# A change to a kernel

A Trainium2 kernel in Tile. Each change is traced through the code before it is run; then its result is given, and at the end why.

## The inputs

From the reference program:

~~~python
D_MODEL = 2048
BATCH = 1
SEQ = 256
DEPTH = 1
HEAD_DIM = 128
ATTN_WIDTH = D_MODEL // 2
ATTN_HEADS = ATTN_WIDTH // HEAD_DIM
CONV_WIDTH = D_MODEL - ATTN_WIDTH
CONV_GROUPS = CONV_WIDTH // HEAD_DIM
MIX_WIDTH = ATTN_WIDTH + CONV_WIDTH
IN_WIDTH = 3 * ATTN_WIDTH + 2 * CONV_WIDTH
DILATED_PATTERNS = ((128, 1), (512, 4), (2048, 16))
CONV_KERNEL = 31
D_FF = 5632
ROPE_THETA = 10000.0
NORM_EPS = 1e-6
N_MOD = 9
MASK_VALUE = -1e30
kernel_name = "hybrid_dilated_attn_conformer_conv_macaron"
_first_inputs = setup_inputs
_narrow_inputs = setup_inputs
~~~

The reference program's inputs, by name, type and shape:

~~~text
x: float32 [1, 256, 2048]
c: float32 [1, 2048]
w_ada: float32 [1, 2048, 18432]
b_ada: float32 [1, 18432]
ffn1_pre_g: float32 [1, 2048]
ffn1_w_gate: float32 [1, 2048, 5632]
ffn1_w_up: float32 [1, 2048, 5632]
ffn1_w_down: float32 [1, 5632, 2048]
ffn1_post_g: float32 [1, 2048]
mix_pre_g: float32 [1, 2048]
w_in: float32 [1, 2048, 5120]
conv_w: float32 [1, 31, 1024]
conv_b: float32 [1, 1024]
conv_ln_g: float32 [1, 1024]
conv_ln_b: float32 [1, 1024]
attn_out_g: float32 [1, 1024]
conv_out_g: float32 [1, 1024]
w_out: float32 [1, 2048, 2048]
mix_post_g: float32 [1, 2048]
ffn2_pre_g: float32 [1, 2048]
ffn2_w_gate: float32 [1, 2048, 5632]
ffn2_w_up: float32 [1, 2048, 5632]
ffn2_w_down: float32 [1, 5632, 2048]
ffn2_post_g: float32 [1, 2048]
~~~

## The kernel

This version passes the check below.

~~~python
from contextlib import ExitStack
import numpy as np
import concourse.bass as bass
import concourse.tile as tile
from concourse import mybir
from concourse._compat import with_exitstack
F32 = mybir.dt.float32
F32R = mybir.dt.float32r
AF = mybir.ActivationFunctionType
ALU = mybir.AluOpType
AX = mybir.AxisListType
PSUM = bass.MemoryType.PSUM
P = 128
D = 2048
S = 256
NT = S // P
F = 5632
NK = D // P
BLK = 512
HD = 128
HEADS = 8
HB = 4
AW = 1024
CW = 1024
NCT = CW // P
TAPS = 31
PAD = TAPS // 2
EPS = 1e-6
CH = 2
MW = 1024
HEAD = 4
TAIL = 4
JF = 4
CRATE = 1.8
LRATE = 0.72
MRATE = 0.8
RD = 2
AD = 2
UD = 1
RAW = 7
HILO = 4
SLOT = 4 * (S + 2 * PAD)
STAGES1 = ((0, 4), (4, 8), (8, 12), (12, 16))
STAGES2 = ((0, 4), (4, 10), (10, 16))
@with_exitstack
def encoder_layer(ctx, tc, a, consts, out):
    nc = tc.nc
    keep = ctx.enter_context(tc.tile_pool(name="keep", bufs=1))
    wpool = ctx.enter_context(tc.tile_pool(name="wpool", bufs=HILO))
    mpool = ctx.enter_context(tc.tile_pool(name="mpool", bufs=2))
    work = ctx.enter_context(tc.tile_pool(name="work", bufs=1))
    psum = ctx.enter_context(tc.tile_pool(name="psum", bufs=3 * NT, space=PSUM))
    tpsum = ctx.enter_context(tc.tile_pool(name="tpsum", bufs=2, space=PSUM))
    def f32(t):
        return t.bitcast(F32)
    def tr_ps(name):
        return tpsum.tile([P, 512], F32, tag="tr", name=name)
    def mm_ps(name):
        return [psum.tile([P, BLK], F32, tag="mm", name=f"{name}_t{t}") for t in range(NT)]
    def small(name, n, dt=F32):
        return work.tile([P, n], dt, tag="small", bufs=12, name=name)
    def junk(name):
        return work.tile([P, BLK], F32, tag="junk", name=name)
    lanes = []
    def lane(gen, rate):
        entry = [gen, rate, 0.0]
        lanes.append(entry)
        return entry
    def step(entry):
        try:
            next(entry[0])
        except StopIteration:
            lanes.remove(entry)
    later = []
    def defer(chunks, fn):
        later.append([chunks, fn])
    def tick():
        for entry in list(later):
            entry[0] -= 1
            if entry[0] <= 0:
                later.remove(entry)
                entry[1]()
        for entry in list(lanes):
            entry[2] += entry[1]
            while entry[2] >= 1.0 and entry in lanes:
                entry[2] -= 1.0
                step(entry)
    def drain(entry):
        while entry in lanes:
            step(entry)
    def drain_all():
        for entry in list(lanes):
            drain(entry)
    ident = keep.tile([P, P], F32, name="ident")
    crow = work.tile([NK, P], F32, tag="rows", name="crow")
    nc.scalar.dma_start(crow, a["c"].rearrange("o (j p) -> (o j) p", p=P))
    nc.scalar.dma_start(ident, consts["ident"])
    ones = keep.tile([P, P], F32, name="ones")
    nc.vector.memset(ones, 1.0)
    mhalf = keep.tile([P, 1], F32, name="mhalf")
    nc.vector.memset(mhalf, -0.5)
    cact = keep.tile([P, NK], F32, name="cact")
    ps = tr_ps("ps_c")
    nc.tensor.transpose(ps[:, :NK], crow, ident[:NK, :NK])
    nc.scalar.activation(cact, ps[:, :NK], AF.Silu)
    pcols = {}
    def load_cols(names, i):
        rows = work.tile([P, P], F32, tag="rows", name=f"rows{i}")
        at = 0
        for name in names:
            n = a[name].shape[1] // P
            nc.gpsimd.dma_start(rows[at:at + n, :], a[name].rearrange("o (j p) -> (o j) p", p=P))
            pcols[name] = (at, n, i)
            at += n
        prm = keep.tile([P, sum(a[n].shape[1] for n in names) // P], F32, name=f"prm{i}")
        ps = tr_ps(f"ps_prm{i}")
        nc.tensor.transpose(ps[:, :at], rows[:at, :], ident[:at, :at])
        nc.scalar.copy(prm[:, :at], ps[:, :at])
        pcols[i] = prm
    def pcol(name, j=None):
        o, n, i = pcols[name]
        prm = pcols[i]
        return prm[:, o:o + n] if j is None else prm[:, o + j:o + j + 1]
    x = keep.tile([P, NT, D], F32, name="x")
    w_ada = a["w_ada"]
    b_ada = a["b_ada"]
    def mod_sum(vs, c0, n):
        both = mpool.tile([P, MW], F32, tag="acc", name=f"acc{vs[0]}_{c0}")
        nc.gpsimd.memset(both, 0.0)
        accs = []
        for m, v in enumerate(vs):
            n0 = v * D + c0
            acc = both[:, m * n:(m + 1) * n]
            nc.gpsimd.dma_start(acc[0:1, :], b_ada[0:1, n0:n0 + n])
            accs.append(acc)
        kt = CH * BLK // n
        for j0 in range(0, NK, kt):
            ws = []
            for v in vs:
                n0 = v * D + c0
                raw = wpool.tile([P, CH, BLK], F32, tag="raw", bufs=RAW, name=f"ada{v}_{c0}_{j0}")
                w = raw.rearrange("p a b -> p (a b)").rearrange("p (j n) -> p j n", n=n)
                nc.sync.dma_start(w, w_ada[j0 * P:(j0 + kt) * P, n0:n0 + n].rearrange(
                    "(j p) n -> p j n", p=P))
                ws.append(w)
            for j in range(kt):
                for w, acc in zip(ws, accs):
                    nc.vector.scalar_tensor_tensor(acc, w[:, j, :], cact[:, j0 + j:j0 + j + 1], acc,
                                                   op0=ALU.mult, op1=ALU.add)
            for v in vs:
                yield
        return accs
    def mod_cols(vs, dsts, c0, n):
        accs = yield from mod_sum(vs, c0, n)
        for v, dst, acc in zip(vs, dsts, accs):
            for m in range(0, n, BLK):
                nj = min(BLK, n - m) // P
                ps = tr_ps(f"psc{v}_{c0 + m}")
                for j in range(nj):
                    nc.tensor.transpose(ps[:, j * P:(j + 1) * P], acc[:, m + j * P:m + (j + 1) * P],
                                        ident)
                jk = junk(f"jc{v}_{c0 + m}")
                for j in range(nj):
                    d = (c0 + m) // P + j
                    nc.scalar.activation(jk[:, :P], ps[:, j * P:(j + 1) * P], AF.Copy,
                                         accum_out=dst[:, d:d + 1])
    def affine_tiles(i):
        return (keep.tile([P, NK], F32, name=f"A{i}"), keep.tile([P, NK], F32, name=f"B{i}"))
    def mod_affine(vsh, vsc, gname, A, B, c0, n):
        if 2 * n <= MW:
            yield from mod_cols((vsc, vsh), (A, B), c0, n)
        else:
            yield from mod_cols((vsc,), (A,), c0, n)
            yield from mod_cols((vsh,), (B,), c0, n)
        j0, j1 = c0 // P, (c0 + n) // P
        nc.vector.scalar_tensor_tensor(A[:, j0:j1], A[:, j0:j1], 1.0, pcol(gname)[:, j0:j1],
                                       op0=ALU.add, op1=ALU.mult)
    def mod_gate(v, gname, factor, gc):
        for c0 in range(0, D, MW):
            yield from mod_cols((v,), (gc,), c0, MW)
        nc.vector.scalar_tensor_tensor(gc, gc, factor, pcol(gname), op0=ALU.mult, op1=ALU.mult)
    def gate_tile(gc, i):
        G = [slot(f"a{p}4", [P, NT, BLK], f"G{i}{p}") for p in "hl"]
        for n in range(0, D, BLK):
            ps = tr_ps(f"psg{i}_{n}")
            for j in range(BLK // P):
                g = gc[:, n // P + j:n // P + j + 1]
                nc.tensor.matmul(ps[:, j * P:(j + 1) * P], g.to_broadcast([P, P]), ident,
                                 start=True, stop=True)
            nc.scalar.copy(G[n // MW][:, n % MW // BLK, :], ps)
        return G
    def slot(tag, shape, name, dt=F32):
        n = int(np.prod(shape[1:]))
        t = work.tile([P, SLOT if tag in ("ah5", "al5") else 4 * S], dt, tag=tag, name=name)[:, :n]
        if len(shape) == 3:
            t = t.rearrange("p (a b) -> p a b", b=shape[2])
        elif len(shape) == 4:
            t = t.rearrange("p (a b c) -> p a b c", b=shape[2], c=shape[3])
        return t
    class Parts:
        def __init__(self, base, tag, slots):
            self.base, self.tag, self.hi, self.lo = base, tag, [], []
            for i in slots:
                self.add(i)
        def add(self, i):
            self.put(len(self.hi), f"{self.tag}h{i}", f"{self.tag}l{i}")
        def put(self, n, hi, lo):
            for parts, tag, p in ((self.hi, hi, "h"), (self.lo, lo, "l")):
                parts.extend([None] * (n + 1 - len(parts)))
                parts[n] = slot(tag, [P, 4, S], f"{self.base}{p}{n}", F32R)
        def h(self, k, n=1):
            return self.hi[k // 4][:, k % 4:k % 4 + n, :]
        def l(self, k, n=1):
            return self.lo[k // 4][:, k % 4:k % 4 + n, :]
    def wchunk(w, r0, kt, cols, name):
        raw = wpool.tile([P, CH, BLK], F32, tag="raw", bufs=RAW, name=f"raw_{name}")
        hi = wpool.tile([P, CH, BLK], F32R, tag="hi", name=f"hi_{name}")
        lo = wpool.tile([P, CH, BLK], F32R, tag="lo", name=f"lo_{name}")
        r, h, l = raw[:, :kt, :], hi[:, :kt, :], lo[:, :kt, :]
        n = BLK // len(cols)
        for m, n0 in enumerate(cols):
            nc.sync.dma_start(r[:, :, m * n:(m + 1) * n],
                              w[r0:r0 + kt * P, n0:n0 + n].rearrange("(j p) n -> p j n", p=P))
        nc.scalar.copy(h, r)
        nc.vector.tensor_tensor(l, r, f32(h), op=ALU.subtract)
        return h, l
    class Group:
        def __init__(self, ps, xT, w, k0, nk, n0, name, first=True, last=True, kx=0):
            self.ps, self.xT, self.w, self.k0, self.nk, self.name = ps, xT, w, k0, nk, name
            self.cols = n0 if isinstance(n0, tuple) else (n0,)
            self.first, self.last, self.kx = first, last, kx
            self.chunks = -(-nk // CH)
        def load(self, c):
            kt = min(CH, self.nk - c * CH)
            return wchunk(self.w, (self.k0 + c * CH) * P, kt, self.cols, f"{self.name}_{c}")
        def products(self, c, t, hl):
            ts = slice(t * P, (t + 1) * P)
            o = self.ps[t]
            for j in range(min(CH, self.nk - c * CH)):
                k = c * CH + j
                xh = self.xT.h(self.kx + k)[:, 0, ts]
                xl = self.xT.l(self.kx + k)[:, 0, ts]
                h, l = hl[0][:, j, :], hl[1][:, j, :]
                nc.tensor.matmul(o, xh, h, start=self.first and k == 0, stop=False)
                nc.tensor.matmul(o, xh, l, start=False, stop=False)
                nc.tensor.matmul(o, xl, h, start=False, stop=self.last and k == self.nk - 1)
    def in_step(work):
        hls = [g.load(c) for g, c in work]
        for t in range(NT):
            for (g, c), hl in zip(work, hls):
                g.products(c, t, hl)
        for _ in work:
            tick()
    def group(*args, head=0, tail=0, **kw):
        g = Group(*args, **kw)
        head = min(head, g.chunks - tail)
        mid = range(head, g.chunks - tail)
        for cs in (range(head), *([c] for c in mid), range(g.chunks - tail, g.chunks)):
            in_step([(g, c) for c in cs])
    def square_sum(src, dst, name):
        nc.scalar.activation(junk(name)[:, :src.shape[-1]], src, AF.Square, accum_out=dst)
    def rstd_parts(ssp, n, name, act=False):
        k = ssp.shape[-1]
        ms, r = small(f"s_{name}", 1), small(name, 1)
        if act:
            nc.scalar.activation(junk(f"j_{name}")[:, :k], ssp, AF.Copy, scale=1.0 / n, bias=EPS / k,
                                 accum_out=ms)
        else:
            nc.vector.tensor_reduce(ms, ssp, axis=AX.X, op=ALU.add)
            nc.vector.tensor_scalar(ms, ms, 1.0 / n, EPS, op0=ALU.mult, op1=ALU.add)
        nc.gpsimd.tensor_tensor(r, ms, mhalf, op=ALU.pow)
        return r
    def diag_of(r, name, act=False):
        d = work.tile([P, P], F32, tag="diag", bufs=2, name=name)
        if act:
            nc.scalar.activation(d, ident, AF.Copy, scale=r)
        else:
            nc.vector.tensor_scalar(d, ident, r, None, op0=ALU.mult)
        return d
    def split_to(dst, k, n, src, ts=slice(0, S)):
        hi, lo = dst.h(k, n)[:, :, ts], dst.l(k, n)[:, :, ts]
        nc.scalar.copy(hi, src)
        nc.vector.tensor_tensor(lo, src, f32(hi), op=ALU.subtract)
    def pre_norm(hT, dg, A, B, j0, j1, i, t0=0, t1=NT):
        n = (t1 - t0) * P
        for j in range(j0, j1, 2):
            ps = tr_ps(f"pst{i}_{j}_{t0}")
            hf = work.tile([P, 2, S], F32, tag="hf", bufs=2, name=f"hf{i}_{j}_{t0}")
            h = hf[:, :, :n]
            for jj in range(2):
                o = ps[:, jj * S:jj * S + n]
                for t in range(t0, t1):
                    nc.tensor.matmul(o[:, (t - t0) * P:(t - t0 + 1) * P],
                                     x[:, t, (j + jj) * P:(j + jj + 1) * P], dg[t],
                                     start=True, stop=True)
                nc.scalar.activation(h[:, jj, :], o, AF.Identity,
                                     bias=B[:, j + jj:j + jj + 1], scale=A[:, j + jj:j + jj + 1])
            split_to(hT, j, 2, h, slice(t0 * P, t1 * P))
    def transposed(src, ps, n=2):
        for jj in range(n):
            for t in range(NT):
                nc.tensor.transpose(ps[:, jj * S + t * P:jj * S + (t + 1) * P],
                                    src[:, t, jj * P:(jj + 1) * P], ident)
        return ps.rearrange("p (j s) -> p j s", s=S)
    def post_block(f, ssp, G, t, db):
        square_sum(f[db][:, t, :], ssp[:, t * 4 + db:t * 4 + db + 1], "jp")
        nc.vector.tensor_tensor(f[db][:, t, :], f[db][:, t, :], G[db // 2][:, db % 2, :],
                                op=ALU.mult)
    def f_tiles(i, tags=("fs0", "fs1", "fs2", "fs3")):
        return [slot(tag, [P, NT, BLK], f"f{i}_{db}") for db, tag in enumerate(tags)]
    def post_rstd(ssp, i, t):
        return rstd_parts(ssp[:, t * 4:(t + 1) * 4], D, f"pr{i}_{t}")
    def post_add(f, r, i, t):
        sx = small(f"sx{i}_{t}", 4)
        for db in range(4):
            xs = x[:, t, db * BLK:(db + 1) * BLK]
            nc.vector.scalar_tensor_tensor(xs, f[db][:, t, :], r, xs, op0=ALU.mult, op1=ALU.add)
            square_sum(xs, sx[:, db:db + 1], "jx")
        return diag_of(rstd_parts(sx, D, f"r{i}_{t}"), f"dg{i}_{t}")
    def next_norm(f, ssp, A, B, j1, i):
        hT = Parts(f"h{i}", "h", range(4))
        jh = min(HEAD * CH, j1)
        dg = [post_add(f, post_rstd(ssp, i, 0), i, 0)]
        pre_norm(hT, dg, A, B, 0, JF, i, 0, 1)
        dg.append(post_add(f, post_rstd(ssp, i, 1), i, 1))
        pre_norm(hT, dg, A, B, JF, jh, i, 0, 1)
        pre_norm(hT, dg, A, B, 0, jh, i, 1, 2)
        pre_norm(hT, dg, A, B, jh, j1, i)
        return hT, dg
    def act_out(aT, i, gs, pu, name):
        k0 = 4 * len(aT.hi)
        ac = work.tile([P, NT, BLK], F32, tag="ac", name=f"ac{name}")
        for t in range(NT):
            nc.vector.tensor_tensor(ac[:, t, :], pu[t], gs[:, t, :], op=ALU.mult)
        def turn(q):
            src = transposed(ac[:, :, q * 256:(q + 1) * 256], tr_ps(f"pa{name}_{q}"))
            split_to(aT, k0 + 2 * q, 2, src)
        aT.add(i)
        defer(AD, lambda: turn(0))
        defer(AD + 1, lambda: turn(1))
    def gs_tile(name):
        return work.tile([P, NT, BLK], F32, tag="gs", name=f"gs{name}")
    def ffn_up(aT, slot_i, hT, wg, wu, b, i):
        pg = mm_ps(f"pg{i}_{b}")
        group(pg, hT, wg, 0, NK, b * BLK, f"g{i}_{b}")
        gs = gs_tile(f"{i}_{b}")
        for t in range(NT):
            nc.scalar.activation(gs[:, t, :], pg[t], AF.Silu)
        pu = mm_ps(f"pu{i}_{b}")
        group(pu, hT, wu, 0, NK, b * BLK, f"u{i}_{b}")
        act_out(aT, slot_i, gs, pu, f"{i}_{b}")
    def ffn_down(f, aT, wd, ba, bb, th, G, ssp, i):
        for db in range(4):
            pd = mm_ps(f"pd{i}_{th}_{db}")
            group(pd, aT, wd, ba * 4, (bb - ba) * 4, db * BLK, f"d{i}_{th}_{db}",
                  tail=TAIL if th == 1 and db == 3 else 0)
            for t in range(NT):
                if th == 0:
                    nc.scalar.copy(f[db][:, t, :], pd[t])
                else:
                    nc.vector.tensor_tensor(f[db][:, t, :], pd[t], f[db][:, t, :], op=ALU.add)
                if th == 1:
                    post_block(f, ssp, G, t, db)
    ROUNDS = ((0, 6, (0, 1, 2, 3, 4, 5)), (6, 11, (0, 1, 2, 3, 5)))
    def ffn_start(hT, wg, wu, i, stages, mods_of, norm_of, last_lane, begin=None):
        nb = ROUNDS[0][1]
        aT = Parts(f"a{i}_0", "a", ())
        sums = {}
        for b in range(nb):
            for n, w in enumerate("gu"):
                sums[w, b] = slot(f"a{'hl'[n]}{b}" if b < 4 else f"fs{2 * (b - 4) + n}",
                                  [P, NT, BLK], f"sum{w}{i}_{b}")
        def open_group(w, b, s, ka, kb, ps, first=True, last=True):
            wt = wg if w == "g" else wu
            return Group(ps, hT, wt, ka, kb - ka, b * BLK, f"{w}{i}_{b}_{s}_{ka}", kx=ka,
                         first=first, last=last)
        def run(g):
            for c in range(g.chunks):
                in_step([(g, c)])
        order = [(w, b) for b in range(nb) for w in "gu"]
        for s, (k0, k1) in enumerate(stages):
            begun, ahead = {}, 0
            if s == 0 and begin:
                begun, ahead = begin(open_group, run, order)
            nxt = None
            if s + 1 < len(stages):
                nxt = lane(mods_of(s + 1), 4 * (stages[s + 1][1] - k1) / (nb * (k1 - k0) - 2 - ahead))
            else:
                lane(*last_lane)
            for w, b in order:
                if nxt is not None and (w, b) == order[-1]:
                    drain(nxt)
                    norm_of(s + 1)
                ps, ka = begun.get((w, b), (None, k0))
                if ps is None:
                    ps = mm_ps(f"p{w}{i}_{b}_{s}")
                if ka < k1:
                    run(open_group(w, b, s, ka, k1, ps, first=ka == k0))
                dst = sums[w, b]
                for t in range(NT):
                    if s == 0:
                        nc.scalar.copy(dst[:, t, :], ps[t])
                    else:
                        nc.vector.tensor_tensor(dst[:, t, :], ps[t], dst[:, t, :], op=ALU.add)
                if s + 1 == len(stages):
                    if w == "g":
                        gs = gs_tile(f"{i}_{b}")
                        for t in range(NT):
                            nc.scalar.activation(gs[:, t, :], dst[:, t, :], AF.Silu)
                    else:
                        act_out(aT, ROUNDS[0][2][b], gs, [dst[:, t, :] for t in range(NT)], f"{i}_{b}")
        return aT
    def ffn_rest(hT, aT, wg, wu, wd, gate, i):
        for th, (ba, bb, slots) in enumerate(ROUNDS):
            if th > 0:
                aT = Parts(f"a{i}_{th}", "a", ())
                for b in range(ba, bb):
                    ffn_up(aT, slots[b - ba], hT, wg, wu, b, i)
            else:
                f = f_tiles(i)
                ssp = small(f"ssp{i}", 8)
            G = gate() if th == 1 else None
            ffn_down(f, aT, wd, ba, bb, th, G, ssp, i)
        return f, ssp
    A1, B1 = affine_tiles(1)
    A2, B2 = affine_tiles(2)
    A3, B3 = affine_tiles(3)
    def stage_mods(vsh, vsc, gname, A, B, k0, k1):
        while k0 < k1:
            n = min(BLK // P, k1 - k0)
            yield from mod_affine(vsh, vsc, gname, A, B, k0 * P, n * P)
            k0 += n
    def ffn1_mods(s):
        return stage_mods(0, 1, "ffn1_pre_g", A1, B1, *STAGES1[s])
    def ffn2_mods(s):
        return stage_mods(6, 7, "ffn2_pre_g", A3, B3, *STAGES2[s])
    sx = [small(f"sx0_{t}", 4) for t in range(NT)]
    first = ffn1_mods(0)
    for n in range(4 * STAGES1[0][1]):
        next(first)
        if n % 2 == 1 and n < 8:
            db = n // 2
            for t in range(NT):
                xs = x[:, t, db * BLK:(db + 1) * BLK]
                nc.sync.dma_start(xs, a["x"][t * P:(t + 1) * P, db * BLK:(db + 1) * BLK])
                square_sum(xs, sx[t][:, db:db + 1], "jx")
        if n == 0:
            load_cols(("ffn1_pre_g", "mix_pre_g", "ffn2_pre_g", "ffn1_post_g", "mix_post_g",
                       "ffn2_post_g"), 0)
    dg = [diag_of(rstd_parts(sx[t], D, f"r0_{t}", act=True), f"dg0_{t}", act=True) for t in range(NT)]
    for _ in first:
        pass
    hT = Parts("h1", "h", range(4))
    pre_norm(hT, dg, A1, B1, *STAGES1[0], "1_0")
    def begin2(open_group, run, order):
        gs, k1 = {}, STAGES2[0][1]
        for w, b in order[:2]:
            ps = mm_ps(f"p{w}2_{b}_0")
            gs[w, b] = open_group(w, b, 0, 0, k1, ps)
        in_step([(g, c) for g in gs.values() for c in range(g.chunks)])
        return {k: (g.ps, k1) for k, g in gs.items()}, k1
    load_cols(("conv_b", "conv_ln_g", "conv_ln_b", "attn_out_g", "conv_out_g"), 1)
    g1, g2, g3 = [keep.tile([P, NK], F32, name=f"gc{i}") for i in (1, 2, 3)]
    def later_mods():
        yield from mod_gate(2, "ffn1_post_g", 0.5, g1)
        for c0 in range(0, D, MW):
            yield from mod_affine(3, 4, "mix_pre_g", A2, B2, c0, MW)
        yield from mod_gate(5, "mix_post_g", 1.0, g2)
    aT = ffn_start(hT, a["ffn1_w_gate"], a["ffn1_w_up"], 1, STAGES1, ffn1_mods,
                   lambda s: pre_norm(hT, dg, A1, B1, *STAGES1[s], f"1_{s}"),
                   (later_mods(), LRATE))
    f, ssp = ffn_rest(hT, aT, a["ffn1_w_gate"], a["ffn1_w_up"], a["ffn1_w_down"],
                      lambda: gate_tile(g1, 1), 1)
    drain_all()
    hT, dg = next_norm(f, ssp, A2, B2, NK, 2)
    w_in = a["w_in"]
    cos = work.tile([P, NT, HD // 2], F32, name="cos")
    sin = work.tile([P, NT, 2, HD // 2], F32, name="sin")
    lnc = work.tile([P, NT, S], F32, name="lnc")
    nc.sync.dma_start(cos, consts["cos"].rearrange("(t p) h -> p t h", p=P))
    nc.sync.dma_start(sin, consts["sin"].rearrange("(t p) (r h) -> p t r h", p=P, r=2))
    nc.sync.dma_start(lnc, consts["lnc"].rearrange("(t p) k -> p t k", p=P))
    cw = work.tile([P, NCT, TAPS], F32, name="cw")
    cwr = work.tile([TAPS, CW], F32, tag="gs", name="cwr")
    nc.sync.dma_start(cwr, a["conv_w"])
    for ct in range(NCT):
        ps = tr_ps(f"pcw{ct}")
        nc.tensor.transpose(ps[:, :TAPS], cwr[:, ct * P:(ct + 1) * P], ident[:TAPS, :TAPS])
        nc.scalar.copy(cw[:, ct, :], ps[:, :TAPS])
    UW = S + 2 * PAD
    uT = [slot(f"a{p}5", [P, 4, UW], f"uT{p}") for p in "hl"]
    co = [slot(f"ah{i}", [P, 4, S], f"co{i}") for i in range(2)]
    attn = [slot(f"ah{2 + i}", [P, NT, BLK], f"attn{i}") for i in range(2)]
    for u in uT:
        nc.gpsimd.memset(u[:, :, :PAD], 0.0)
        nc.gpsimd.memset(u[:, :, PAD + S:], 0.0)
    def in_group(o, name, head=0):
        ps = mm_ps(f"p{name}")
        group(ps, hT, w_in, 0, NK, o, name, head=head)
        return ps
    def conv():
        for ct in range(0, NCT, 2):
            for k in range(TAPS):
                for c in (ct, ct + 1):
                    d = co[c // 4][:, c % 4, :]
                    src = uT[c // 4][:, c % 4, k:k + S]
                    w = cw[:, c, k:k + 1]
                    if k == 0:
                        nc.vector.tensor_scalar(d, src, w, pcol("conv_b", c), op0=ALU.mult,
                                                op1=ALU.add)
                    else:
                        nc.vector.scalar_tensor_tensor(d, src, w, d, op0=ALU.mult, op1=ALU.add)
                yield
    def rope_T(pt, name, tag):
        src = [p.rearrange("p (h r e) -> p h r e", h=HB, r=2) for p in pt]
        ra = gs_tile(f"ra_{name}")
        rb = work.tile([P, NT, BLK], F32, tag="ac", name=f"rb_{name}")
        rav = ra.rearrange("p t (h r e) -> p t h r e", h=HB, r=2)
        rbv = rb.rearrange("p t (h r e) -> p t h r e", h=HB, r=2)
        c = [cos[:, t, None, None, :].to_broadcast([P, HB, 2, HD // 2]) for t in range(NT)]
        for t in range(NT):
            nc.vector.tensor_tensor(rav[:, t], src[t], c[t], op=ALU.mult)
            for r in range(2):
                sg = sin[:, t, r, None, :].to_broadcast([P, HB, HD // 2])
                nc.vector.tensor_tensor(rbv[:, t, :, r, :], src[t][:, :, 1 - r, :], sg, op=ALU.mult)
            nc.gpsimd.tensor_tensor(ra[:, t, :], ra[:, t, :], rb[:, t, :], op=ALU.add)
        T = slot(tag, [P, HB, S], f"T{name}")
        def turn(q):
            pst = transposed(ra[:, :, q * 256:(q + 1) * 256], tr_ps(f"prt_{name}_{q}"))
            nc.scalar.copy(T[:, 2 * q:2 * q + 2, :], pst)
        defer(RD, lambda: turn(0))
        defer(RD + 1, lambda: turn(1))
        return T
    scale = HD ** -0.5
    v_of = {}
    sa = small("sa", 4)
    def attention(hb, qT, kT):
        eTs = [slot(f"al{2 + i}", [P, 2, NT, S], f"eT{hb}_{i}") for i in range(2)]
        sms, zs = {}, {}
        def scores(h):
            pss = tr_ps(f"pss{hb}_{h}")
            for t in range(NT):
                nc.tensor.matmul(pss[:, t * S:(t + 1) * S], qT[:, h, t * P:(t + 1) * P], kT[:, h, :],
                                 start=True, stop=True)
            sm = work.tile([P, NT, S], F32, tag="hf", bufs=2, name=f"sm{hb}_{h}")
            nc.vector.scalar_tensor_tensor(sm, pss.rearrange("p (t k) -> p t k", k=S), scale, lnc,
                                           op0=ALU.mult, op1=ALU.add)
            nmx = small(f"nmx{hb}_{h}", NT)
            nc.vector.tensor_reduce(nmx, sm, axis=AX.X, op=ALU.max, negate=True)
            z = work.tile([P, NT], F32, tag="z", bufs=5, name=f"z{hb}_{h}")
            for t in range(NT):
                nc.scalar.activation(sm[:, t, :], sm[:, t, :], AF.Exp, bias=nmx[:, t:t + 1], scale=1.0,
                                     accum_out=z[:, t:t + 1])
            nc.vector.reciprocal(z, z)
            sms[h], zs[h] = sm, z
        def turn(h):
            pse = tr_ps(f"pse{hb}_{h}")
            for kt in range(NT):
                for t in range(NT):
                    nc.tensor.transpose(pse[:, kt * S + t * P:kt * S + (t + 1) * P],
                                        sms[h][:, t, kt * P:(kt + 1) * P], ident)
            nc.scalar.copy(eTs[h // 2][:, h % 2], pse.rearrange("p (k s) -> p k s", s=S))
        def output(h):
            eT, v = eTs[h // 2][:, h % 2], v_of[hb]
            pso = tr_ps(f"pso{hb}_{h}")
            for t in range(NT):
                for kt in range(NT):
                    nc.tensor.matmul(pso[:, t * HD:(t + 1) * HD], eT[:, kt, t * P:(t + 1) * P],
                                     v[:, kt, h * HD:(h + 1) * HD], start=(kt == 0), stop=(kt == NT - 1))
            for t in range(NT):
                nc.scalar.activation(attn[hb][:, t, h * HD:(h + 1) * HD], pso[:, t * HD:(t + 1) * HD],
                                     AF.Copy, scale=zs[h][:, t:t + 1])
        for _ in range(RD + 1):
            yield
        for n in range(HB + 1):
            if n < HB:
                scores(n)
                yield
            if n > 0:
                turn(n - 1)
                yield
        while hb not in v_of:
            yield
        for h in range(HB):
            output(h)
            yield
        for t in range(NT):
            square_sum(attn[hb][:, t, :], sa[:, t * 2 + hb:t * 2 + hb + 1], "ja")
    mT = Parts("m", "h", ())
    def attn_parts(hb, hi, lo):
        mT.put(hb, hi, lo)
        for q in range(2):
            k = hb * 4 + 2 * q
            src = transposed(attn[hb][:, :, q * 256:(q + 1) * 256], tr_ps(f"pma{k}"))
            h = work.tile([P, 2, S], F32, tag="hf", bufs=2, name=f"hfm_{k}")
            for jj in range(2):
                nc.scalar.activation(h[:, jj, :], src[:, jj, :], AF.Copy,
                                     scale=pcol("attn_out_g", k + jj))
            split_to(mT, k, 2, h)
            yield
    def heads(hb):
        qT = rope_T(in_group(hb * BLK, f"q{hb}"), f"q{hb}", f"fs{2 * hb}")
        kT = rope_T(in_group(AW + hb * BLK, f"k{hb}"), f"k{hb}", f"fs{2 * hb + 1}")
        def chain():
            yield from attention(hb, qT, kT)
            yield
            yield from attn_parts(hb, *(("fs0", "fs1") if hb == 0 else ("hh1", "hl1")))
        att = chain()
        if hb == 1:
            att = lane(att, 1.0)
        pv = in_group(2 * AW + hb * BLK, f"v{hb}")
        v = slot(f"al{hb}", [P, NT, BLK], f"v{hb}")
        for t in range(NT):
            nc.scalar.copy(v[:, t, :], pv[t])
        v_of[hb] = v
        return att
    def chan_sum(src, name):
        ps = tr_ps(name)
        for ct in range(NCT):
            nc.tensor.matmul(ps[:, :S], ones, src(ct), start=(ct == 0), stop=(ct == NCT - 1))
        return ps[:, :S]
    def co_at(ct):
        return co[ct // 4][:, ct % 4, :]
    def rstd_cols(ps, n, name):
        rep = work.tile([P, S], F32, tag="ln", name=f"rep{name}")
        nc.scalar.activation(rep, ps, AF.Copy, scale=1.0 / n, bias=EPS)
        yield
        pt = tr_ps(f"pt{name}")
        for t in range(NT):
            nc.tensor.transpose(pt[:, t * P:(t + 1) * P], rep[:, t * P:(t + 1) * P], ident)
        r = small(f"rc{name}", NT)
        nc.vector.tensor_copy(r, pt.rearrange("p (t s) -> p t s", s=P)[:, :NT, 0])
        nc.gpsimd.tensor_tensor(r, r, mhalf.to_broadcast([P, NT]), op=ALU.pow)
        return r
    def layer_norm():
        sqt = [slot(f"a{p}5", [P, 4, S], f"sq{p}") for p in "hl"]
        def sq(ct):
            return sqt[ct // 4][:, ct % 4, :]
        mu = work.tile([P, S], F32, tag="ln", name="mu")
        nc.scalar.activation(mu, chan_sum(co_at, "psmu"), AF.Copy, scale=1.0 / CW)
        yield
        for ct in range(NCT):
            nc.vector.tensor_tensor(co_at(ct), co_at(ct), mu, op=ALU.subtract)
            nc.scalar.activation(sq(ct), co_at(ct), AF.Square)
            if ct % 4 == 3:
                yield
        yield
        rl = yield from rstd_cols(chan_sum(sq, "psvar"), CW, "l")
        yield
        ps = tr_ps("psrl")
        for t in range(NT):
            nc.tensor.matmul(ps[:, t * P:(t + 1) * P], rl[:, t:t + 1].to_broadcast([P, P]), ident,
                             start=True, stop=True)
        rlr = work.tile([P, S], F32, tag="ln", name="rlr")
        nc.scalar.copy(rlr, ps[:, :S])
        yield
        for ct in range(NCT):
            c = co_at(ct)
            nc.vector.tensor_tensor(c, c, rlr, op=ALU.mult)
            nc.scalar.activation(c, c, AF.Silu, bias=pcol("conv_ln_b", ct),
                                 scale=pcol("conv_ln_g", ct))
            if ct % 2 == 1:
                yield
        for ct in range(0, NCT, 2):
            if ct % 4 == 0:
                mT.put(2 + ct // 4, f"hh{2 + ct // 4}", f"hl{2 + ct // 4}")
            h = work.tile([P, 2, S], F32, tag="hf", bufs=2, name=f"hfc_{ct}")
            for jj in range(2):
                nc.scalar.activation(sq(ct + jj), co_at(ct + jj), AF.Square)
                nc.vector.tensor_scalar(h[:, jj, :], co_at(ct + jj), pcol("conv_out_g", ct + jj), None,
                                        op0=ALU.mult)
            split_to(mT, 8 + ct, 2, h)
            yield
        rc["conv"] = yield from rstd_cols(chan_sum(sq, "pscr"), CW, "c")
    def conv_chain():
        yield from conv()
        conv_entry[1] = 1.0
        while 1 not in v_of:
            yield
        yield from layer_norm()
    rc = {}
    QC = BLK // 2
    conv_entry = None
    for g in range(CW // QC):
        ps = in_group((3 * AW + g * QC, 3 * AW + CW + g * QC), f"c{g}", head=HEAD if g == 0 else 0)
        gs = gs_tile(f"c{g}")
        ac = work.tile([P, NT, BLK], F32, tag="ac", name=f"cac{g}")
        for t in range(NT):
            nc.scalar.activation(gs[:, t, :QC], ps[t][:, QC:], AF.Sigmoid)
            nc.vector.tensor_tensor(ac[:, t, :QC], ps[t][:, :QC], gs[:, t, :QC], op=ALU.mult)
        def turn(g=g, ac=ac):
            nonlocal conv_entry
            src = transposed(ac[:, :, :QC], tr_ps(f"pcu{g}"))
            c = 2 * (g % 2)
            nc.scalar.copy(uT[g // 2][:, c:c + 2, PAD:PAD + S], src)
            if g == 0:
                conv_entry = lane(conv_chain(), CRATE)
        defer(UD, turn)
    G2 = gate_tile(g2, 2)
    att0 = lane(heads(0), 1.0)
    att1 = heads(1)
    drain(att0)
    att1[1] = 1.4
    mods = lane(ffn2_mods(0), MRATE)
    f = f_tiles("m", ("fs2", "fs3", "al0", "al1"))
    ssp = small("sspm", 8)
    w_out = a["w_out"]
    pos = [mm_ps(f"po{db}") for db in range(3)]
    for db in range(3):
        group(pos[db], mT, w_out, 0, 4, db * BLK, f"oa{db}", last=False)
    drain(att1)
    ra = [rstd_parts(sa[:, t * 2:t * 2 + 2], AW, f"ra{t}") for t in range(NT)]
    for db in range(4):
        if db < 3:
            po = pos[db]
            group(po, mT, w_out, 4, 4, db * BLK, f"ob{db}", first=False, kx=4)
        else:
            po = mm_ps("po3")
            group(po, mT, w_out, 0, 8, db * BLK, "oa3")
        for t in range(NT):
            nc.scalar.activation(f[db][:, t, :], po[t], AF.Copy, scale=ra[t])
    drain(conv_entry)
    drain(mods)
    r2 = rc["conv"]
    for db in range(4):
        po = mm_ps(f"pc{db}")
        group(po, mT, w_out, 8, 8, db * BLK, f"oc{db}", kx=8, tail=TAIL if db == 3 else 0)
        for t in range(NT):
            nc.vector.scalar_tensor_tensor(f[db][:, t, :], po[t], r2[:, t:t + 1],
                                           f[db][:, t, :], op0=ALU.mult, op1=ALU.add)
            post_block(f, ssp, G2, t, db)
    hT, dg = next_norm(f, ssp, A3, B3, STAGES2[0][1], 3)
    aT = ffn_start(hT, a["ffn2_w_gate"], a["ffn2_w_up"], 2, STAGES2, ffn2_mods,
                   lambda s: pre_norm(hT, dg, A3, B3, *STAGES2[s], f"3_{s}"),
                   (mod_gate(8, "ffn2_post_g", 0.5, g3), 0.3), begin2)
    f, ssp = ffn_rest(hT, aT, a["ffn2_w_gate"], a["ffn2_w_up"], a["ffn2_w_down"],
                      lambda: gate_tile(g3, 3), 2)
    for t in range(NT):
        r = post_rstd(ssp, 4, t)
        for db in range(4):
            s = slice(db * BLK, (db + 1) * BLK)
            o = f[db][:, t, :]
            nc.vector.scalar_tensor_tensor(o, o, r, x[:, t, s], op0=ALU.mult, op1=ALU.add)
            nc.sync.dma_start(out[t * P:(t + 1) * P, s], o)
def _constants():
    half = HD // 2
    inv = np.float32(10000.0) ** (-np.arange(half, dtype=np.float32) / np.float32(half))
    ang = np.arange(S, dtype=np.float32)[:, None] * inv.astype(np.float32)[None, :]
    ang = ang.astype(np.float64)
    i = np.arange(S)[:, None]
    j = np.arange(S)[None, :]
    count = np.zeros((S, S), np.int64)
    for window, dilation in ((128, 1), (512, 4), (2048, 16)):
        n = window // (2 * dilation)
        count += ((i - j) % dilation == 0) & (np.abs(i - j) // dilation <= n)
    lnc = np.where(count > 0, np.log(np.maximum(count, 1)), -1e30)
    return {
        "ident": np.eye(P, dtype=np.float32),
        "cos": np.cos(ang).astype(np.float32),
        "sin": np.concatenate([-np.sin(ang), np.sin(ang)], axis=1).astype(np.float32),
        "lnc": lnc.astype(np.float32),
    }
_LAYERED = ("w_ada", "ffn1_w_gate", "ffn1_w_up", "ffn1_w_down", "w_in", "conv_w", "w_out",
            "ffn2_w_gate", "ffn2_w_up", "ffn2_w_down", "x")
_INS = ("x", "c", "w_ada", "b_ada", "ffn1_pre_g", "ffn1_w_gate", "ffn1_w_up", "ffn1_w_down",
        "ffn1_post_g", "mix_pre_g", "w_in", "conv_w", "conv_b", "conv_ln_g", "conv_ln_b",
        "attn_out_g", "conv_out_g", "w_out", "mix_post_g", "ffn2_pre_g", "ffn2_w_gate",
        "ffn2_w_up", "ffn2_w_down", "ffn2_post_g")
def kernel(**inputs):
    import concourse.bacc as _bacc
    from concourse.bass_utils import run_bass_kernel_spmd as _run
    nc = _bacc.Bacc("TRN2", target_bir_lowering=False, num_devices=1)
    arrays, a, consts = {}, {}, {}
    for name in _INS:
        v = np.ascontiguousarray(inputs[name])
        if name in _LAYERED:
            v = v.reshape(v.shape[1:])
        arrays[f"in_{name}"] = v
        a[name] = nc.dram_tensor(f"in_{name}", v.shape, mybir.dt.from_np(v.dtype),
                                 kind="ExternalInput").ap()
    for name, v in _constants().items():
        arrays[f"const_{name}"] = v
        consts[name] = nc.dram_tensor(f"const_{name}", v.shape, mybir.dt.from_np(v.dtype),
                                      kind="ExternalInput").ap()
    out = nc.dram_tensor("out", (S, D), F32, kind="ExternalOutput").ap()
    with tile.TileContext(nc) as tc:
        encoder_layer(tc, a, consts, out)
    r = _run(nc, [arrays], core_ids=[0])
    return r.results[0]["out"].reshape(1, S, D)
~~~

## The check

Each version is built for the chip and then run in the instruction-level simulator with its race detector on. The run must end, and the outputs must be finite and agree with the reference within bounds. A version can fail by a data race, a semaphore race, a deadlock, NaN or inf, wrong values, a read of memory that it has not written, or a refusal by the build. The simulator fills memory that was never written with NaN and refuses most reads of bytes that still belong to an earlier tile. Tile gives a tile its slot at its first write; tiles of one tag take their slots in the order in which the code first writes them, while other ready work may be reordered; a deadlock over slots is found when the kernel is built.

## Change 1, to the kernel above

~~~diff
--- before.py
+++ after.py
@@ -222,17 +222,22 @@
             nc.sync.dma_start(r[:, :, m * n:(m + 1) * n],
                               w[r0:r0 + kt * P, n0:n0 + n].rearrange("(j p) n -> p j n", p=P))
         nc.scalar.copy(h, r)
-        nc.vector.tensor_tensor(l, r, f32(h), op=ALU.subtract)
-        return h, l
+        def rest():
+            nc.vector.tensor_tensor(l, r, f32(h), op=ALU.subtract)
+        return (h, l), rest
     class Group:
         def __init__(self, ps, xT, w, k0, nk, n0, name, first=True, last=True, kx=0):
             self.ps, self.xT, self.w, self.k0, self.nk, self.name = ps, xT, w, k0, nk, name
             self.cols = n0 if isinstance(n0, tuple) else (n0,)
             self.first, self.last, self.kx = first, last, kx
             self.chunks = -(-nk // CH)
-        def load(self, c):
+        def begin_load(self, c):
             kt = min(CH, self.nk - c * CH)
             return wchunk(self.w, (self.k0 + c * CH) * P, kt, self.cols, f"{self.name}_{c}")
+        def load(self, c):
+            hl, rest = self.begin_load(c)
+            rest()
+            return hl
         def products(self, c, t, hl):
             ts = slice(t * P, (t + 1) * P)
             o = self.ps[t]
@@ -244,19 +249,33 @@
                 nc.tensor.matmul(o, xh, h, start=self.first and k == 0, stop=False)
                 nc.tensor.matmul(o, xh, l, start=False, stop=False)
                 nc.tensor.matmul(o, xl, h, start=False, stop=self.last and k == self.nk - 1)
-    def in_step(work):
-        hls = [g.load(c) for g, c in work]
+    def in_step(work, hls=None):
+        hls = hls or [g.load(c) for g, c in work]
         for t in range(NT):
             for (g, c), hl in zip(work, hls):
                 g.products(c, t, hl)
         for _ in work:
             tick()
-    def group(*args, head=0, tail=0, **kw):
-        g = Group(*args, **kw)
+    def run_group(g, head=0, tail=0, hls=None):
         head = min(head, g.chunks - tail)
         mid = range(head, g.chunks - tail)
         for cs in (range(head), *([c] for c in mid), range(g.chunks - tail, g.chunks)):
-            in_step([(g, c) for c in cs])
+            in_step([(g, c) for c in cs], hls)
+            hls = None
+    def group(*args, head=0, tail=0, **kw):
+        run_group(Group(*args, **kw), head, tail)
+    class Ahead:
+        def __init__(self, work):
+            self.work, self.hls, self.rests = work, [], []
+        def cast(self):
+            if len(self.hls) < len(self.work):
+                g, c = self.work[len(self.hls)]
+                hl, rest = g.begin_load(c)
+                self.hls.append(hl)
+                self.rests.append(rest)
+        def rest(self):
+            if self.rests:
+                self.rests.pop(0)()
     def square_sum(src, dst, name):
         nc.scalar.activation(junk(name)[:, :src.shape[-1]], src, AF.Square, accum_out=dst)
     def rstd_parts(ssp, n, name, act=False):
@@ -310,23 +329,39 @@
         return [slot(tag, [P, NT, BLK], f"f{i}_{db}") for db, tag in enumerate(tags)]
     def post_rstd(ssp, i, t):
         return rstd_parts(ssp[:, t * 4:(t + 1) * 4], D, f"pr{i}_{t}")
-    def post_add(f, r, i, t):
-        sx = small(f"sx{i}_{t}", 4)
+    def post_add(f, r, i, t, sx):
         for db in range(4):
             xs = x[:, t, db * BLK:(db + 1) * BLK]
             nc.vector.scalar_tensor_tensor(xs, f[db][:, t, :], r, xs, op0=ALU.mult, op1=ALU.add)
             square_sum(xs, sx[:, db:db + 1], "jx")
-        return diag_of(rstd_parts(sx, D, f"r{i}_{t}"), f"dg{i}_{t}")
-    def next_norm(f, ssp, A, B, j1, i):
-        hT = Parts(f"h{i}", "h", range(4))
+    IN_ORDER = {mybir.EngineType.DVE, mybir.EngineType.Activation}
+    def next_norm(hT, f, ssp, A, B, j1, i, evict, ahead):
         jh = min(HEAD * CH, j1)
-        dg = [post_add(f, post_rstd(ssp, i, 0), i, 0)]
-        pre_norm(hT, dg, A, B, 0, JF, i, 0, 1)
-        dg.append(post_add(f, post_rstd(ssp, i, 1), i, 1))
-        pre_norm(hT, dg, A, B, JF, jh, i, 0, 1)
-        pre_norm(hT, dg, A, B, 0, jh, i, 1, 2)
-        pre_norm(hT, dg, A, B, jh, j1, i)
-        return hT, dg
+        sx = [small(f"sx{i}_{t}", 4) for t in range(NT)]
+        with tc.manual_schedule(engines=IN_ORDER):
+            evict(0)
+            r = post_rstd(ssp, i, 0)
+            ahead.cast()
+            ahead.rest()
+            ahead.cast()
+            post_add(f, r, i, 0, sx[0])
+            evict(1)
+            dg = [diag_of(rstd_parts(sx[0], D, f"r{i}_0"), f"dg{i}_0")]
+            ahead.rest()
+            ahead.cast()
+            pre_norm(hT, dg, A, B, 0, 2, i, 0, 1)
+            r = post_rstd(ssp, i, 1)
+            pre_norm(hT, dg, A, B, 2, JF, i, 0, 1)
+            ahead.rest()
+            ahead.cast()
+            post_add(f, r, i, 1, sx[1])
+            pre_norm(hT, dg, A, B, JF, JF + 2, i, 0, 1)
+            ahead.rest()
+            dg.append(diag_of(rstd_parts(sx[1], D, f"r{i}_1"), f"dg{i}_1"))
+            if JF + 2 < jh:
+                pre_norm(hT, dg, A, B, JF + 2, jh, i, 0, 1)
+            pre_norm(hT, dg, A, B, 0, jh, i, 1, 2)
+        return dg
     def act_out(aT, i, gs, pu, name):
         k0 = 4 * len(aT.hi)
         ac = work.tile([P, NT, BLK], F32, tag="ac", name=f"ac{name}")
@@ -354,13 +389,16 @@
             pd = mm_ps(f"pd{i}_{th}_{db}")
             group(pd, aT, wd, ba * 4, (bb - ba) * 4, db * BLK, f"d{i}_{th}_{db}",
                   tail=TAIL if th == 1 and db == 3 else 0)
-            for t in range(NT):
+            def evict(t, db=db, pd=pd):
                 if th == 0:
                     nc.scalar.copy(f[db][:, t, :], pd[t])
                 else:
                     nc.vector.tensor_tensor(f[db][:, t, :], pd[t], f[db][:, t, :], op=ALU.add)
-                if th == 1:
                     post_block(f, ssp, G, t, db)
+            if th == 1 and db == 3:
+                return evict
+            for t in range(NT):
+                evict(t)
     ROUNDS = ((0, 6, (0, 1, 2, 3, 4, 5)), (6, 11, (0, 1, 2, 3, 5)))
     def ffn_start(hT, wg, wu, i, stages, mods_of, norm_of, last_lane, begin=None):
         nb = ROUNDS[0][1]
@@ -420,8 +458,8 @@
                 f = f_tiles(i)
                 ssp = small(f"ssp{i}", 8)
             G = gate() if th == 1 else None
-            ffn_down(f, aT, wd, ba, bb, th, G, ssp, i)
-        return f, ssp
+            evict = ffn_down(f, aT, wd, ba, bb, th, G, ssp, i)
+        return f, ssp, evict
     A1, B1 = affine_tiles(1)
     A2, B2 = affine_tiles(2)
     A3, B3 = affine_tiles(3)
@@ -453,12 +491,9 @@
     hT = Parts("h1", "h", range(4))
     pre_norm(hT, dg, A1, B1, *STAGES1[0], "1_0")
     def begin2(open_group, run, order):
-        gs, k1 = {}, STAGES2[0][1]
-        for w, b in order[:2]:
-            ps = mm_ps(f"p{w}2_{b}_0")
-            gs[w, b] = open_group(w, b, 0, 0, k1, ps)
-        in_step([(g, c) for g in gs.values() for c in range(g.chunks)])
-        return {k: (g.ps, k1) for k, g in gs.items()}, k1
+        in_step(ahead.work, ahead.hls)
+        k1 = STAGES2[0][1]
+        return {k: (g.ps, k1) for k, g in zip(order2, heads2)}, k1
     load_cols(("conv_b", "conv_ln_g", "conv_ln_b", "attn_out_g", "conv_out_g"), 1)
     g1, g2, g3 = [keep.tile([P, NK], F32, name=f"gc{i}") for i in (1, 2, 3)]
     def later_mods():
@@ -469,10 +504,17 @@
     aT = ffn_start(hT, a["ffn1_w_gate"], a["ffn1_w_up"], 1, STAGES1, ffn1_mods,
                    lambda s: pre_norm(hT, dg, A1, B1, *STAGES1[s], f"1_{s}"),
                    (later_mods(), LRATE))
-    f, ssp = ffn_rest(hT, aT, a["ffn1_w_gate"], a["ffn1_w_up"], a["ffn1_w_down"],
-                      lambda: gate_tile(g1, 1), 1)
+    f, ssp, evict = ffn_rest(hT, aT, a["ffn1_w_gate"], a["ffn1_w_up"], a["ffn1_w_down"],
+                             lambda: gate_tile(g1, 1), 1)
     drain_all()
-    hT, dg = next_norm(f, ssp, A2, B2, NK, 2)
+    hT = Parts("h2", "h", range(4))
+    QC = BLK // 2
+    ps_c0 = mm_ps("pc0")
+    first = Group(ps_c0, hT, a["w_in"], 0, NK, (3 * AW, 3 * AW + CW), "c0")
+    ahead = Ahead([(first, c) for c in range(HEAD)])
+    dg = next_norm(hT, f, ssp, A2, B2, NK, 2, evict, ahead)
+    in_step(ahead.work, ahead.hls)
+    pre_norm(hT, dg, A2, B2, HEAD * CH, NK, 2)
     w_in = a["w_in"]
     cos = work.tile([P, NT, HD // 2], F32, name="cos")
     sin = work.tile([P, NT, 2, HD // 2], F32, name="sin")
@@ -494,9 +536,9 @@
     for u in uT:
         nc.gpsimd.memset(u[:, :, :PAD], 0.0)
         nc.gpsimd.memset(u[:, :, PAD + S:], 0.0)
-    def in_group(o, name, head=0):
+    def in_group(o, name):
         ps = mm_ps(f"p{name}")
-        group(ps, hT, w_in, 0, NK, o, name, head=head)
+        group(ps, hT, w_in, 0, NK, o, name)
         return ps
     def conv():
         for ct in range(0, NCT, 2):
@@ -679,10 +721,14 @@
             yield
         yield from layer_norm()
     rc = {}
-    QC = BLK // 2
     conv_entry = None
     for g in range(CW // QC):
-        ps = in_group((3 * AW + g * QC, 3 * AW + CW + g * QC), f"c{g}", head=HEAD if g == 0 else 0)
+        if g == 0:
+            ps = ps_c0
+            for c in range(HEAD, first.chunks):
+                in_step([(first, c)])
+        else:
+            ps = in_group((3 * AW + g * QC, 3 * AW + CW + g * QC), f"c{g}")
         gs = gs_tile(f"c{g}")
         ac = work.tile([P, NT, BLK], F32, tag="ac", name=f"cac{g}")
         for t in range(NT):
@@ -725,17 +771,29 @@
     for db in range(4):
         po = mm_ps(f"pc{db}")
         group(po, mT, w_out, 8, 8, db * BLK, f"oc{db}", kx=8, tail=TAIL if db == 3 else 0)
-        for t in range(NT):
+        def evict(t, db=db, po=po):
             nc.vector.scalar_tensor_tensor(f[db][:, t, :], po[t], r2[:, t:t + 1],
                                            f[db][:, t, :], op0=ALU.mult, op1=ALU.add)
             post_block(f, ssp, G2, t, db)
-    hT, dg = next_norm(f, ssp, A3, B3, STAGES2[0][1], 3)
+        if db < 3:
+            for t in range(NT):
+                evict(t)
+    hT = Parts("h3", "h", range(4))
+    order2 = [("g", 0), ("u", 0)]
+    heads2 = []
+    for w, b in order2:
+        wt = a["ffn2_w_gate" if w == "g" else "ffn2_w_up"]
+        heads2.append(Group(mm_ps(f"p{w}2_{b}_0"), hT, wt, 0, STAGES2[0][1], b * BLK,
+                            f"{w}2_{b}_0_0"))
+    ahead = Ahead([(g, c) for g in heads2 for c in range(g.chunks)])
+    dg = next_norm(hT, f, ssp, A3, B3, STAGES2[0][1], 3, evict, ahead)
     aT = ffn_start(hT, a["ffn2_w_gate"], a["ffn2_w_up"], 2, STAGES2, ffn2_mods,
                    lambda s: pre_norm(hT, dg, A3, B3, *STAGES2[s], f"3_{s}"),
                    (mod_gate(8, "ffn2_post_g", 0.5, g3), 0.3), begin2)
-    f, ssp = ffn_rest(hT, aT, a["ffn2_w_gate"], a["ffn2_w_up"], a["ffn2_w_down"],
-                      lambda: gate_tile(g3, 3), 2)
+    f, ssp, evict = ffn_rest(hT, aT, a["ffn2_w_gate"], a["ffn2_w_up"], a["ffn2_w_down"],
+                             lambda: gate_tile(g3, 3), 2)
     for t in range(NT):
+        evict(t)
         r = post_rstd(ssp, 4, t)
         for db in range(4):
             s = slice(db * BLK, (db + 1) * BLK)
~~~

### Trace

1. Hunks in diff order.
- `wchunk` returns `(h, l), rest`, and the subtract that writes `lo` moves into `rest()`. Tags raw (7 slots), hi and lo (4 each).
- `Group.begin_load` and `Group.load` split the cast from the subtract.
- `in_step(work, hls=None)`, `run_group`, and class `Ahead`, which queues casts and rests.
- `post_add` takes `sx` and no longer returns a diagonal.
- `next_norm` is rewritten under `tc.manual_schedule(engines=IN_ORDER)` for the Vector and Scalar engines. It interleaves `evict`, casts, rests and `pre_norm` pieces. Tags small, diag, tr, hf, hh*, hl*.
- `ffn_down` returns `evict` for th 1, db 3, and `ffn_rest` passes it on.
- `begin2` consumes `ahead`. The first call site builds `ps_c0` and `first`, then runs a second `pre_norm` on columns 8..16.
- `in_group` loses `head`, and the g == 0 conv group continues from chunk 4.
- The mix loop keeps `evict` for db 3. The second call site builds `order2` and `heads2`. The final loop calls `evict(t)`.

2. Split of `wchunk`. Does every caller still get `lo` written before its matmuls? `load` calls `begin_load`, then `rest()`, then returns `hl`. In `Ahead`, the first next_norm holds four works, `(first, 0..3)`. The calls in `next_norm` are cast, rest, cast, rest, cast, rest, cast, rest. That makes four casts and four rests, popped in order. `in_step(ahead.work, ahead.hls)` comes afterwards with four pairs. For the second call, `heads2` has two groups of nk 4, so two chunks each and again four works. Counts agree, so no `lo` is read unwritten.

3. Slots for weights. Four hi and four lo tiles are live from the casts until `in_step`. Do the first writes wait on something later? The four preceding hi and lo tiles belong to the tail chunks of the last down or out group. Their matmuls were emitted before `next_norm` and need only casts emitted before it. Nothing else takes hi or lo between the casts and `in_step`, because only `wchunk` takes them and `pre_norm` does not call it. Raw needs four of seven. No slot cycle appears.

4. Delayed eviction. For th 1, db 3 `ffn_down` returns `evict` with `db` and `pd` bound as defaults. For th 0 the loop finishes and returns None, then the th 1 result replaces it. The mm tag has 3 * NT = 6 slots. The two `pd` tiles stay live beside two of `ps_c0` in the first call, or the two `po` tiles beside four of `heads2` in the second. In the second call 2 + 4 = 6, which fits, and those four are first written only after `evict`. `G` uses ah4 and al4; no new writer of either tag is emitted before the last `evict`. This closes.

5. In-order Vector and Scalar queues in `next_norm`. `evict(0)` needs the finished `pd[0]`. `post_rstd(ssp, i, 0)` reads columns 0..3, of which column 3 is written by the `square_sum` in `evict(0)`. `post_add(..., 0, sx[0])` needs `r` from GpSimd, whose inputs are already issued. `evict(1)` precedes `post_rstd(ssp, i, 1)`. `diag_of` for t 0 follows all four squares of `sx[0]`. `dg[1]` is appended before `pre_norm(hT, dg, A, B, 0, jh, i, 1, 2)`, the first call that indexes it. Every hf tile is written by Scalar and read by Scalar and Vector in the same order, so the two hf slots and two tr slots rotate. No operation waits on a later one of its own queue. The internals of `manual_schedule` are not printed.

6. Column ranges, first call. `j1` = NK = 16 and `jh` = min(4 * 2, 16) = 8. The t 0 calls cover 0..2, 2..4 (JF = 4), 4..6 and 6..8. The t 1 call covers 0..8. The outer `pre_norm(hT, dg, A2, B2, HEAD * CH, NK, 2)` covers 8..16 for both t. `A2` and `B2` were filled over all 16 columns by `later_mods`, which `drain_all` finishes. This call is complete.

7. Column ranges, second call. `j1` = `STAGES2[0][1]` = 4, so `jh` = min(8, 4) = 4. The t 0 calls are 0..2, then `pre_norm(hT, dg, A, B, 2, JF, i, 0, 1)` for 2..4, then `pre_norm(hT, dg, A, B, JF, JF + 2, i, 0, 1)` for 4..6. Only the following call is guarded, by `if JF + 2 < jh:`, that is 6 < 4, which is false. The 4..6 call has no guard. The replaced line was `pre_norm(hT, dg, A, B, JF, jh, i, 0, 1)`, which is range(4, 4, 2) and empty.

8. Who wrote `A3[:, 4:6]` and `B3[:, 4:6]` before this? The operands are `bias=B[:, j + jj:j + jj + 1], scale=A[:, j + jj:j + jj + 1]` with j = 4 and jj = 0, 1. The only prior writer is `ffn2_mods(0)`, which runs `stage_mods(6, 7, "ffn2_pre_g", A3, B3, 0, 4)`. With n = min(4, 4) = 4, `mod_cols` writes `dst[:, d:d + 1]` for d = 0..3, and the affine line touches `A[:, 0:4]`. Columns 4..9 come from `ffn2_mods(1)`, created by the `lane(mods_of(s + 1), ...)` in `ffn_start`, which is called after `next_norm`. No earlier memset of `A3` or `B3` exists; `affine_tiles` only allocates. Does a later write get ordered first? No: the read is earlier in the code and the later write must wait for it.

9. Consequence. `A3` and `B3` are in the keep pool, with one slot and a name of their own, so those bytes never belonged to another tile and are filled with NaN. The Identity ACTIVATE computes `func(scale * in + bias)` per the Trainium skill's ScalarE page, and NaN scale and bias give NaN for h. `split_to` then puts NaN into hi and lo of `hT` columns 4 and 5 for t 0. Does it reach the outputs? Stage 0 products use k 0..3 only, and `norm_of(1)` runs `pre_norm(hT, dg, A3, B3, 4, 10, ...)` over both t, which overwrites those columns before stage 1 reads them. The NaN therefore appears on the way, in the ACTIVATE result, rather than in the final output.

10. Remaining places. `begin2` reads `ahead`, `order2` and `heads2`, all assigned before `ffn_start` is called. At the final loop `evict(t)` precedes `post_rstd(ssp, 4, t)`. The g == 0 branch continues chunks 4..7 with k from 8, so `start` stays False there and `stop` falls on k 15. `sx` tiles are first written by their squares in code order, with about eleven small tiles against 12 slots. These close.

11. Weighing. One fault stands, certain on every schedule: the unguarded 4..6 call in the second `next_norm` reads modulation columns not yet computed. The scale and bias are NaN by the fill, so a non-finite intermediate is the likely first report; a report as an unwritten read is the alternative. If neither is reported, the later overwrite would leave the outputs right. The forecast is a failure by NaN on the way.

Verdict before the run: it produces NaN or inf (chance of passing: 8 in 100).

### Result

The version read memory that it had not written, or went out of bounds.

~~~text
RuntimeError: Attempt to read data for sbuf tensor B3_91 (id: 17) accessed memory that's uninitialized
~~~

## Trying a fix

Steps 7 and 8 hold. The message's `B3_91` is the bias operand of the unguarded 4..6 call, with `jh` = 4 in the second `next_norm`. A repair can end that call at `jh`, as the replaced line did, and keep 4..6 where `jh` = 8.

~~~diff
--- before.py
+++ after.py
@@ -356,5 +356,5 @@
             ahead.cast()
             post_add(f, r, i, 1, sx[1])
-            pre_norm(hT, dg, A, B, JF, JF + 2, i, 0, 1)
+            pre_norm(hT, dg, A, B, JF, min(JF + 2, jh), i, 0, 1)
             ahead.rest()
             dg.append(diag_of(rstd_parts(sx[1], D, f"r{i}_1"), f"dg{i}_1"))
~~~

With `jh` = 4 the range is (4, 4, 2), so nothing is read from columns 4 and 5 of `A3` or `B3`; with `jh` = 8 the call still covers 4..6. No tile is added, and one hf and one tr tile fall away. The remaining risk is a fault in the last feed-forward or the final `evict(t)` loop, which the stopped run may not have reached; the counts of steps 2, 4 and 10 speak against one. Chance of passing: 91 in 100.

The patched version passed the check.

The run confirms that the patched version builds, ends and agrees with the reference; it was not run on a chip. The patch cures the fault, since the read of unwritten columns is gone. It adds no order and gives up no part of the change: the first `next_norm` call runs the same pieces. No other place needs mending: the next piece, for 6..8, is already skipped when `jh` is 4.

## Why change 1 failed

The rule that decides the case comes from the check: a read of memory that the version has not written can fail it, even where the result is later overwritten. Before the change, `JF, jh` as bounds kept this piece empty in the second call.

By the code, a chip would only waste work (not run): stage 0 uses `hT` columns 0 to 3, and `norm_of(1)` rewrites 4 to 9 for both token tiles before stage 1.

The trace in hindsight. The outcome was not the one ranked first: the trace put a non-finite value ahead and an unwritten read as the alternative, and the alternative came. Steps 7 and 8 decided it, and they hold.

Step 9 is false in "The NaN therefore appears on the way, in the ACTIVATE result": the run stopped at the read of B3. Step 11 is false in "a non-finite intermediate is the likely first report", for the same reason.

The first result settles that the build accepts the version and that the simulator run reaches the read. Step 5 rested on `manual_schedule`, whose internals are not printed; the patched version keeps that schedule and passes. No second fault showed.

To carry over. When a shared routine's loop range is cut into pieces with constant bounds, evaluate every piece for each caller's limit, and check that the per-column operands it reads have been written by then, even if the results are overwritten later.
